# A change to a kernel

A Trainium2 kernel in raw Bass. Each change is traced through the code before it is run; then its result is given, and at the end why.

## The inputs

From the reference program:

~~~python
D_MODEL = 1024
BATCH = 1
SEQ = 512
DEPTH = 2
CTX_LEN = 256
GRID_W = 64
MIX_W = D_MODEL
FOURIER_W = MIX_W // 4
FOURIER_GROUPS = 4
FOURIER_GD = FOURIER_W // FOURIER_GROUPS
POOL_W = MIX_W // 4
POOL_WINDOWS = (2, 4, 8, 16)
POOL_GD = POOL_W // len(POOL_WINDOWS)
ATTN_W = MIX_W - FOURIER_W - POOL_W
QK_DIM = 64
V_DIM = 2 * QK_DIM
N_HEADS = ATTN_W // V_DIM
QK_W = N_HEADS * 2 * QK_DIM
Q_BLOCK = 128
ROPE_THETA = 10000.0
EPS = 1e-6
A_OFF = 0
B_OFF = A_OFF + FOURIER_W
Q_OFF = B_OFF + POOL_W
K_OFF = Q_OFF + QK_W
V_OFF = K_OFF + QK_W
G_OFF = V_OFF + ATTN_W
IN_W = G_OFF + MIX_W
HEAD_DIM = 128
RET_HEADS = D_MODEL // (2 * HEAD_DIM)
RET_DK = HEAD_DIM
RET_DV = HEAD_DIM
HGRN_HEADS = D_MODEL // (2 * HEAD_DIM)
HGRN_DK = HEAD_DIM
HGRN_DV = HEAD_DIM
RET_WIDTH = RET_HEADS * RET_DV
HGRN_WIDTH = HGRN_HEADS * HGRN_DV
MIX_WIDTH = RET_WIDTH + HGRN_WIDTH
RET_QK_W = RET_HEADS * RET_DK
HGRN_QK_W = HGRN_HEADS * HGRN_DK
IN_COLS = sum(SPLIT_SIZES)
D_FF = 2816
def setup_inputs(seed=0):
    out = dict(first_inputs(seed))
    for name, value in second_inputs(seed + 1).items():
        if name != "x":
            out[name + "_2"] = value
    return out
def setup_inputs(seed=0):
    import zlib
    import numpy as np
    out = dict(_drawn_inputs(seed))
    spreads = {}
    factors = {'norm_g': 3.99,
     'qk_norm_g': 8.0,
     'lam_vecs': 4.487,
     'subln_g': 7.383,
     'ret_norm_w_2': 26.189,
     'hgrn_norm_w_2': 27.146,
     'hgrn_lb_logits_2': 8.0,
     'norm1_w_2': 6.784,
     'norm2_w_2': 7.677,
     'ada_b_2': 3.791,
     'conv_b_2': 47.022,
     'final_norm_w_2': 7.33}
    for name, (base, spread) in spreads.items():
        noise = np.random.default_rng([zlib.crc32(name.encode()), seed]).standard_normal(out[name].shape)
        drawn = base * np.exp(spread * noise) if base else spread * noise
        out[name] = jnp.asarray(drawn.astype(out[name].dtype))
    for name, factor in factors.items():
        out[name] = (out[name] * factor).astype(out[name].dtype)
    return out
~~~

## The kernel

This version passes the check below. Parts that the changes do not touch are left out, as marked.

~~~python
import math
from collections import namedtuple
import numpy as np
import concourse.bass as bass
from concourse import mybir
F32 = mybir.dt.float32
F32R = mybir.dt.float32r
BF16 = mybir.dt.bfloat16
I32 = mybir.dt.int32
ALU = mybir.AluOpType
ACT = mybir.ActivationFunctionType
AX = mybir.AxisListType.X
P = 128
D = 1024
KT = D // P
TX = 512
TC = 256
TA = TX + TC
EPS = 1e-6
GRID_W = 64
QK = 64
HEADS = 4
FF = 2816
FFH = FF // P // 2
# ... lines 25 to 33 stand in the diff
VALUE_AT = (0, 1, 2, 3, 5, 8, 11, 14)
GATE_AT = (4, 6, 7, 9, 10, 12, 16, 17)
TILE_A, TILE_B, TILE_Q, TILE_K, TILE_V, TILE_G = 0, 2, 4, 8, 12, 16
RQ, RK, RV, RG, HQ, HF, HI, HG = range(0, 32, 4)
SH1, SC1, G1, SH2, SC2, G2 = range(0, 48, 8)
VECTORS = (("c", 8), ("c_ctx", 8), ("norm_g", 16), ("b_mod", 48), ("pool_scale", 4), ("subln_g", 2), ("qk_norm_g", 4),
           ("ret_norm_w_2", 8), ("hgrn_norm_w_2", 8), ("hgrn_lb_logits_2", 8), ("norm1_w_2", 16), ("norm2_w_2", 16),
           ("final_norm_w_2", 8), ("ada_b_2", 96), ("conv_b_2", 44), ("conv_w_2", 132))
def vector_places():
    at, places = 0, {}
    for name, n in VECTORS:
        places[name] = at
# ... lines 46 to 48 left out
def lay_out(inputs):
# ... lines 50 to 57 left out
    blocks = np.zeros((P, 2, 2, 2, P), np.float32)
    for which, name in enumerate(("w_pool", "w_fourier")):
# ... lines 60 to 70 left out
def tables():
# ... lines 72 to 75 left out
    half = np.kron(np.eye(2), np.ones((QK, QK)))
# ... lines 77 to 87 left out
    square = ["ident", "ones", "ones_half", "rot_axial", "dft_c", "dft_ns"]
# ... lines 89 to 124 left out
    for half in LEVELS:
        mask = (k_ // (2 * half) == q_ // (2 * half)) & (k_ // half % 2 == 0)
        masks.append(mask.reshape(P, -1, 2 * half)[:, :, half:].reshape(P, -1))
    out["level_masks"] = np.concatenate(masks, 1).astype(np.int32)
    out["inv_count"] = inv_counts(TX).astype(f4)
    return out
# ... lines 131 to 144 stand in the diff
    qk_summed qk_rooted qk_inverted k_widened k_spread k_scaled qk_turned qk_roped v_turned v_copied
    gate_curved
    a_prepared_a a_prepared_v a_prepared_g a_cleared a_padded scored biased exped p_combined p_turned p_moved headed head_stored
# ... lines 148 to 161 left out
QUERIES = (TA // P, TX // P)
OUTS = (2, 1)
SPAN = (TA, TX)
def unit(l, h, q):
    return l * HEADS * QUERIES[0] + h * QUERIES[l] + q
class Kernel:
    def __init__(self, nc, dram):
# ... lines 169 to 177 stand in the diff
        self.vector_steps = self.scalar_steps = 0
        self.col, self.columns = VECTOR_PLACES
        self.place_shared()
# ... lines 181 to 184 left out
    def place(self, name, shape, dt=F32, at=None):
        size = 4
        for n in shape[1:]:
            size *= n
        t = self.nc.alloc_sbuf_tensor_at(name, shape, dt, offset=self.top if at is None else at)
        if at is None:
            self.top += (size + 31) // 32 * 32
        return t
    def place_shared(self):
        self.top = 16640
# ... lines 195 to 198 left out
        self.cols = self.place("cols", [P, self.columns])
        self.mod1 = self.place("mod1", [P, 2, 2, 24])
        self.mod2 = self.place("mod2", [P, 96])
        self.act_c = self.place("act_c", [P, 16])
        self.eps = self.place("eps", [P, 1])
        self.small = self.place("small", [P, 64])
        self.roots = self.place("inverse_roots", [P, 48])
        self.ssq = self.place("summed_squares", [P, TA])
        self.lower = self.top
        self.ps = self.nc.alloc_psum_tensor("ps", [P, 8, 512], F32)
    def place_first(self):
# ... lines 210 to 219 stand in the diff
                      [self.place(f"w_lo_first{j}", [P, D], F32R, at=raw + 4096 * j) for j in range(3)])]
        self.rope = self.place("rope", [P, 2, TX])
        self.wblk = self.place("group_weights", [P, 2, 2, 2, P])
        self.norm_gain = self.place("norm_gain", [P, 2, 2, 8])
        room = self.top
        self.proj = self.place("proj", [P, 18, TA])
        self.proj_r = self.place("proj_rounded", [P, 18, TA], F32R, at=room)
        self.mod_chunks = [self.place(f"first_mod{c}", [P, KT, MOD_COLS], at=room + c * 4 * KT * MOD_COLS)
                           for c in range(MOD_SLOTS)]
        self.f_bx = self.place("f_bx", [P, 2, 2, TX], at=room + 7 * 3072)
        width, spare = TX + 32, room + 10 * 3072
        self.pool_pad = self.place("pool_pad", [P, 3, width], at=spare)
        self.pool_mean = self.place("pool_mean", [P, 2, TA], at=spare + 12 * width)
        self.inv_count = self.place("inv_count", [P, 2, TX], at=spare + 12 * width + 6144)
        scratch = self.top
        self.a_q = [self.place(f"a_q{m}", [P, TA], F32R) for m in (0, 1)]
# ... lines 236 to 243 stand in the diff
        self.square = self.place("square", [P, TA], at=scratch + 6 * 3072)
# ... lines 245 to 253 stand in the diff
        stats = self.place("attention_stats", [P, 176])
        self.k_roots, self.q_scales = stats[:, 0:12], stats[:, 12:108].rearrange("p (h s n) -> p h s n", h=HEADS, s=2)
# ... lines 256 to 258 left out
        self.q_roots = self.roots[:, 0:12]
        assert self.top <= 229344, self.top
    def place_second(self):
        self.top = self.lower
        ring = []
        for kind, dt in (("raw", F32), ("hi", F32R), ("lo", F32R)):
# ... lines 265 to 295 left out
        self.square2 = self.place("square_second", [P, TX], at=gates + 12288)
# ... lines 297 to 301 left out
        for tag, at in (("mixer", gates), ("ffn", gates + 16384)):
# ... lines 303 to 308 left out
    def modulation(self, l, first, n=1):
# ... lines 310 to 312 left out
    def column(self, name, k=0, n=1):
        return self.cols[:, self.col[name] + k:self.col[name] + k + n]
    def weight_tile(self, name, l, n, first=0, k=KT):
        return self.dram[name][l].rearrange("(k p) n -> p k n", p=P)[:, first:first + k, n * P:(n + 1) * P]
    def plan_tiles(self):
# ... lines 318 to 322 left out
        def add(stage, n, k, ring, source, pair, parts, evac):
            self.stage_tiles.setdefault(stage, []).append(len(self.tiles))
            self.tiles.append(Tile(stage, n, k, ring, source, pair, parts, evac))
# ... lines 326 to 368 left out
        self.split, splits, at = [], [0, 0], {}
# ... lines 370 to 377 left out
        for u, t in enumerate(self.tiles):
            i = inside[t.stage] = inside.get(t.stage, -1) + 1
            if t.ring == 0:
                slot = u % 3
                raw, hi, lo = self.ring[0]
# ... lines 383 to 386 left out
            else:
# ... lines 388 to 391 left out
                raw, hi, lo = self.ring[1]
# ... lines 393 to 403 left out
        first, skips = {"in2": (0, (10, 20)), "out2": (1, ()), "ffn": (0, (20, 21))}[stage[0]]
# ... lines 405 to 410 left out
        done, turns, landed, last = 0, {}, [0, 0], {}
# ... lines 412 to 452 left out
def settle_vector(k, instruction):
    instruction.then_inc(k.sem.vector_step, 1)
    k.vector_steps += 1
    k.nc.vector.wait_ge(k.sem.vector_step, k.vector_steps)
# ... lines 457 to 461 left out
def round_tile(k, u):
    raw, hi, _ = k.buffers[u]
    k.nc.scalar.wait_ge(*k.landed[u])
    if k.round_after[u]:
        k.nc.scalar.wait_ge(*k.round_after[u])
    k.nc.scalar.activation(hi, raw, ACT.Copy).then_inc(k.sem.weight_rounded, 1)
def split_tile(k, u):
    if k.split[u][0] is not k.sem.weight_split:
        return
    raw, hi, lo = k.buffers[u]
# ... lines 472 to 474 left out
    k.nc.gpsimd.tensor_tensor(lo, raw, hi.bitcast(F32), ALU.subtract).then_inc(k.sem.weight_split, 1)
def split_tile_vector(k, u):
    if k.split[u][0] is not k.sem.weight_split_v:
        return
    raw, hi, lo = k.buffers[u]
# ... lines 480 to 482 left out
    k.nc.vector.tensor_tensor(lo, raw, hi.bitcast(F32), ALU.subtract).then_inc(k.sem.weight_split_v, 1)
# ... lines 484 to 486 left out
    bank, first, count = t.parts[p]
# ... lines 488 to 507 left out
    bank, first, count = t.parts[p]
# ... lines 509 to 535 left out
def linear_sync(k, stage, first=0):
# ... lines 537 to 553 left out
def early_tensor(k, call):
# ... lines 555 to 559 left out
    for step in range(KT + lags[-1]):
# ... lines 561 to 563 left out
        if step == EARLY_SUMS[call]:
# ... lines 565 to 567 left out
            last.then_inc(s.norm_summed, 1)
        if step == EARLY_SPREAD[call]:
            tensor.wait_ge(s.norm_inverted, call + 1)
            for q in range(4):
                over = k.roots[:, q:q + 1].broadcast_to([P, P])
                last = tensor.transpose(spread_roots(k, TX)[:, q * P:(q + 1) * P], over, k.ident)
            last.then_inc(s.norm_spread, 1)
    tensor.wait_ge(s.bias_reduced, biases + 3)
    for n in range(3):
        last = tensor.matmul(k.ps[:, 2, 4 + n:5 + n], k.bias_sums[:, n, :], k.ones[:, 0:1], start=True, stop=True)
# ... lines 578 to 582 left out
def early_row_scalar(k, call, stage, n):
# ... lines 584 to 589 left out
    scalar.activation(k.h2[0][:, n, :], x, ACT.Copy, scale=gain[:, n:n + 1]).then_inc(s.early_high, 1)
def early_add_vector(k, call, n):
# ... lines 592 to 595 left out
    vector.tensor_tensor(k.ssq[:, X_], k.ssq[:, X_], k.early_squares[n % 2][:, :], ALU.add).then_inc(s.early_summed, 1)
# ... lines 597 to 603 left out
    at = early(call)[1] + n
# ... lines 605 to 609 left out
        last = scalar.activation(k.bias_products[n % 2][:, cut], k.buffers[u][0][:, cut], ACT.Copy, scale=shift[:, q:q + 1])
# ... lines 611 to 618 left out
def early_norm_scalar(k, call, stage):
# ... lines 620 to 641 left out
    scalar.activation(k.ssq[:, X_], spread_roots(k, TX), ACT.Copy).then_inc(s.early_moved, 1)
    scalar.wait_ge(s.bias_summed, biases // 3 + 1)
    scalar.activation(k.early_bias, k.ps[:, 2, 4:7], ACT.Copy).then_inc(s.bias_ready, 1)
    round_tile(k, own[5])
def early_norm_vector(k, call):
# ... lines 647 to 655 left out
    vector.wait_ge(s.norm_spread, call + 1)
    for turn in range(KT + 2):
        if turn < KT:
            if turn >= 3:
                vector.wait_ge(s.h_low_v, EARLIER_LOWS + rows + turn - 2)
            vector.scalar_tensor_tensor(k.norm_tmp2[turn % 3][:, :], k.xT[:, turn, X_], gain[:, turn:turn + 1],
                                        spread_roots(k, TX), ALU.mult, ALU.mult).then_inc(s.normed, 1)
# ... lines 663 to 672 left out
    for n in range(3):
# ... lines 674 to 677 left out
        vector.tensor_tensor(product, product, k.ssq[:, X_], ALU.mult).then_inc(s.early_scaled, 1)
# ... lines 679 to 684 left out
def linear_gpsimd(k, stage, then, first=0):
# ... lines 686 to 695 left out
    own, first = k.stage_tiles[stage], 0 if call is None else 3
# ... lines 697 to 751 left out
def scalar_load_condition(k, place, v, which, done=0):
# ... lines 753 to 756 left out
def silu_conditions(k, place, earlier, rows):
    k.nc.scalar.wait_ge(k.sem.condition_landed, 16 * (earlier + len(rows)))
    for v in rows:
        row = k.mod_places[place][0][:, v, :]
        k.nc.scalar.activation(row, row, ACT.Silu).then_inc(k.sem.condition_ready, 1)
def add_squares(k, x, cut, square, n, apart=True):
    vector = k.nc.vector
    squared = vector.tensor_tensor(square, x, x, ALU.mult)
    if n == KT - 1 and apart:
        squared.then_inc(k.sem.last_squared, 1)
# ... lines 767 to 769 left out
    if n == (KT - 2 if apart else KT - 1):
        added.then_inc(k.sem.squares_summed, 1)
    else:
        settle_vector(k, added)
def norm_sums(k, call):
    if call == 0:
        return [k.ps[:, 6, 0:6]]
    if call in EARLY_CALLS:
        return [k.ps[:, 2, 0:4]]
    return [k.ps[:, 4:8, 0], k.ps[:, 4:6, 1]] if call == 1 else [k.ps[:, 2:6, 0]]
def spread_roots(k, t):
    return k.banks(4, t) if t > TX else k.banks(6, t)
def norm_tensor(k, call, t):
    s, tensor = k.sem, k.nc.tensor
    sums = [part[:, q:q + 1] for part in norm_sums(k, call) for q in range(part.shape[1])]
# ... lines 785 to 803 stand in the diff
        over = k.roots[:, q:q + 1].broadcast_to([P, P])
        last = tensor.transpose(spread_roots(k, t)[:, q * P:(q + 1) * P], over, k.ident)
    last.then_inc(s.norm_spread, 1)
# ... lines 807 to 814 left out
def norm_invert(k, call, t):
    vector, roots = k.nc.vector, k.roots[:, 0:t // P]
    vector.wait_ge(k.sem.norm_rooted, call + 1)
    vector.reciprocal(roots, roots).then_inc(k.sem.norm_inverted, 1)
def norm_root(k, call, t):
    scalar = k.nc.scalar
    scalar.activation(k.small[:, 60:61], k.eps[:, 0:1], ACT.Sqrt)
    scalar.wait_ge(k.sem.norm_summed, call + 1)
    at = 0
    for part in norm_sums(k, call):
        n = part.shape[1]
        last = scalar.activation(k.roots[:, at:at + n], part, ACT.Sqrt, bias=k.eps[:, 0:1], scale=1.0 / D)
        at += n
    last.then_inc(k.sem.norm_rooted, 1)
def first_rows_vector(k):
    s, vector, segments = k.sem, k.nc.vector, first_norm_segments(k, 0)
    rstd = spread_roots(k, TA)
    vector.wait_ge(s.norm_spread, 1)
# ... lines 833 to 837 left out
        for first, count, gain, _ in segments:
# ... lines 839 to 842 left out
        for n, (first, count, _, shift) in enumerate(segments):
# ... lines 844 to 855 left out
    rest(KT - 2)
    rest(KT - 1)
# ... lines 858 to 865 stand in the diff
            scalar.activation(k.h_hi[:, q, cut], k.norm_tmp[q % 3][:, cut], ACT.Identity, bias=shift[:, q:q + 1]).then_inc(
                s.h_high, 1)
# ... lines 868 to 871 left out
def norm_vector(k, call, t, segments, tmp, h, pair):
    s, vector = k.sem, k.nc.vector
    norm_invert(k, call, t)
    vector.wait_ge(s.norm_spread, call + 1)
# ... lines 876 to 888 left out
        for first, count, gain, shift in segments:
# ... lines 890 to 908 left out
def norm_scalar(k, call, t, segments, tmp, pair, gains=None, third=None):
# ... lines 910 to 917 left out
        for first, count, gain, shift in segments:
# ... lines 919 to 924 left out
def norm_gpsimd(k, call, t, h, pair, third=None):
# ... lines 926 to 977 left out
        both = len(k.tiles[u].parts) == 2
# ... lines 979 to 1047 left out
    n, tensor, (first, length, g) = k.sem, k.nc.tensor, pool_parts(l)[m]
# ... lines 1049 to 1053 left out
    n, tensor, at, own = k.sem, k.nc.tensor, HEADS * l + h, k.stage_tiles["in", l]
# ... lines 1055 to 1096 left out
    n, tensor, at = k.sem, k.nc.tensor, unit(l, h, j)
    first, count = keys_of(j)
# ... lines 1099 to 1111 left out
    for m, bank, column, b, w in SCORE_PIECES[j >= TX // P]:
        out, keys = k.ps[:, bank, column:column + w], slice(first + b, first + b + w)
        tensor.matmul(out, k.a_q[m][:, cut], k.a_khi[m][:, keys], start=True, stop=False)
        last = tensor.matmul(out, k.a_qz[:, at % 2, m, :], k.proj_r[:, 4 + 3 * h, keys], start=False, stop=True)
# ... lines 1116 to 1121 left out
        at, (first, count) = unit(l, h, j), keys_of(j)
# ... lines 1123 to 1131 left out
        at, (first, count) = unit(l, h, j), keys_of(j)
# ... lines 1133 to 1150 left out
        at = s - spread
# ... lines 1152 to 1163 left out
        at = 6 * (h % 2) + c
        last = tensor.matmul(k.ps[:, 7, at:at + 1], k.head_sq[h % 2][:, c * P:(c + 1) * P], k.ones[:, 0:1], start=True,
                             stop=True)
    last.then_inc(n.head_summed, 1)
def spread_first_head(k, l, h, p, bank):
    n, tensor, (first, count) = k.sem, k.nc.tensor, LENGTHS[l][p]
# ... lines 1170 to 1173 left out
        at = 6 * (h % 2) + first // P + c
        last = tensor.transpose(k.ps[:, bank, c * P:(c + 1) * P], k.head_roots[:, at:at + 1].broadcast_to([P, P]), k.ident)
# ... lines 1176 to 1212 left out
    bank, first, count = t.parts[p]
# ... lines 1214 to 1226 left out
        at = HEADS * l + h
# ... lines 1228 to 1272 left out
def pool_scalar(k, l, m):
    if m >= 2 * parts_of(l):
        return
    n, scalar, (first, length, g) = k.sem, k.nc.scalar, pool_parts(l)[m]
    scalar.wait_ge(n.pool_product, 4 * l + m + 1)
    scalar.activation(place_of(k, 2 + g, slice(first, first + length)), k.ps[:, (2, 5, 6, 3)[m], 0:length], ACT.Copy,
                      scale=k.column("pool_scale", 2 * l + g)).then_inc(n.pool_stored, 1)
def rope_scalar(k, l, h, r):
    n, scalar, at = k.sem, k.nc.scalar, HEADS * l + h
    if r in (0, 5):
# ... lines 1283 to 1285 left out
        scalar.activation((k.k_roots, k.q_roots)[j][:, 0:count], k.ps[:, 7, 0:count], ACT.Sqrt, bias=k.eps[:, 0:1],
                          scale=1.0 / QK).then_inc(n.qk_rooted, 1)
    if r == 1:
        scalar.wait_ge(n.qk_inverted, 2 * at + 1)
        scalar.activation(k.head_sq[0][:, :].rearrange("p (a o) -> p a o", o=QK),
                          k.k_roots.rearrange("p (a o) -> p a o", o=1).broadcast_to([P, 2 * TA // P, QK]),
                          ACT.Copy).then_inc(n.k_widened, 1)
    if r in (7, 8):
        j = r - 7
        scalar.wait_ge(n.v_turned, 2 * at + j + 1)
        scalar.activation(value_blocks(k, h)[:, 4 * j:4 + 2 * j, :],
                          k.ps[:, 7, 0:(4, 2)[j] * P].rearrange("p (c n) -> p c n", n=P), ACT.Copy).then_inc(n.v_copied, 1)
def prepare_scalar(k, l, h, r):
    n, scalar, at = k.sem, k.nc.scalar, HEADS * l + h
    if r == 0:
# ... lines 1301 to 1305 left out
        for m in (0, 1):
            scalar.activation(k.a_khi[m][HALVES[1 - m], :], key_place(k, h)[HALVES[m], :], ACT.Copy).then_inc(
                n.a_prepared_a, 1)
    if r == 1:
        scalar.wait_ge(n.qk_roped, 2 * at + 2)
        for m in (0, 1):
            scalar.activation(k.a_q[m][HALVES[m], 0:SPAN[l]], query_place(k, h)[HALVES[m], 0:SPAN[l]], ACT.Copy).then_inc(
                n.a_prepared_a, 1)
def pad_scalar(k, l, h, j):
    n, scalar, at = k.sem, k.nc.scalar, unit(l, h, j)
# ... lines 1316 to 1321 left out
    for m in (0, 1):
        scalar.activation(k.a_qz[HALVES[m], at % 2, m, :], k.a_q[m][HALVES[m], j * P:(j + 1) * P], ACT.Copy).then_inc(
# ... lines 1324 to 1329 left out
        last = vector.tensor_scalar(k.a_qz[other, :, m, :], k.squares[other, 0:2, :], 0.0, None, ALU.mult)
# ... lines 1331 to 1333 left out
def attention_scalar(k, l, s):
    n, scalar = k.sem, k.nc.scalar
    for h, j in scored_at(l, s - 5):
        at = unit(l, h, j)
        scalar.wait_ge(n.headed, at + 1)
        scalar.activation(query_place(k, h, slice(j * P, (j + 1) * P)), k.ps[:, 6, 2 * P:3 * P], ACT.Copy).then_inc(
            n.head_stored, 1)
    for h, j in scored_at(l, s - 4):
        at, (first, count) = unit(l, h, j), keys_of(j)
# ... lines 1343 to 1345 left out
        scalar.activation(k.a_pt[:, first // P:(first + count) // P, :],
                          k.banks(5, count).rearrange("p (c n) -> p c n", n=P), ACT.Copy).then_inc(n.p_moved, 1)
    for h, j in scored_at(l, s - 1):
        at, (first, count) = unit(l, h, j), keys_of(j)
# ... lines 1350 to 1376 left out
def root_first_heads(k, l, g):
    n, scalar = k.sem, k.nc.scalar
    scalar.wait_ge(n.head_varied, first_groups(l) + g + 1)
    roots = roots_of_group(k, g)
    scalar.activation(roots, roots, ACT.Sqrt).then_inc(n.head_rooted, 1)
def roots_of_group(k, g):
    return k.head_roots[:, (0, 0, 6)[g]:(12, 6, 12)[g]]
def round_row(k, l, row):
    n, scalar, t = k.sem, k.nc.scalar, SPAN[l]
    scalar.wait_ge(n.row_gated, KT * l + row + 1)
    scalar.activation(k.proj_r[:, GATE_AT[row], 0:t], k.proj[:, VALUE_AT[row], 0:t], ACT.Copy).then_inc(n.row_high, 1)
# ... lines 1388 to 1422 left out
    bank, first, count = k.tiles[u].parts[p]
    vector.wait_ge(n.gate_curved, KT * parts_of(0) * l + parts_of(l) * (i - 16) + p + 1)
    place = place_of(k, GATE_AT[i - 16], slice(first, first + count))
    vector.scalar_tensor_tensor(place, place, 1.0, k.ps[:, bank, 0:count], ALU.add, ALU.mult).then_inc(n.evacuated_v, 1)
def pool_vector(k, l, m):
# ... lines 1428 to 1430 left out
    first, length, g = pool_parts(l)[m]
    cut, edge = slice(first, first + length), 16
    low, high, whole = slice(0, 64), slice(64, P), slice(0, P)
# ... lines 1434 to 1448 left out
    for rows, src in ((low, 1), (high, 2)):
        blocks = lambda x: x.rearrange("p (c n) -> p c n", n=P)
# ... lines 1451 to 1455 left out
        last = vector.tensor_tensor(mean[rows, g, cut], mean[rows, g, cut], pad[rows, 0, edge:edge + length], ALU.subtract)
# ... lines 1457 to 1460 left out
    n, vector, at = k.sem, k.nc.vector, HEADS * l + h
# ... lines 1462 to 1474 left out
        place, sines = (key_place, query_place)[j](k, h, X_), k.ssq[:, X_]
# ... lines 1476 to 1483 left out
        first, count = LENGTHS[0][j]
        place = key_place(k, h, slice(first, first + count))
# ... lines 1486 to 1489 left out
    n, vector, at, t = k.sem, k.nc.vector, HEADS * l + h, SPAN[l]
# ... lines 1491 to 1514 left out
    n, vector, at = k.sem, k.nc.vector, unit(l, h, j)
# ... lines 1516 to 1522 left out
    n, vector, at = k.sem, k.nc.vector, unit(l, h, j)
# ... lines 1524 to 1539 left out
        at = s - spread
        if 0 <= at < parts_of(l) * len(heads):
            scale_first_head(k, l, heads[at // parts_of(l)], at % parts_of(l), 7)
def vary_first_heads(k, l, g, heads):
    n, vector, blocks = k.sem, k.nc.vector, SPAN[l] // P
    vector.wait_ge(n.head_summed, HEADS * l + heads[-1] + 1)
    for h in heads:
        totals, at = k.first_sums[:, h, 0:blocks], 6 * (h % 2)
        settle_vector(k, vector.scalar_tensor_tensor(k.head_eps[:, at:at + blocks], totals, EPS, totals, ALU.mult, ALU.mult))
        last = vector.scalar_tensor_tensor(k.head_roots[:, at:at + blocks], k.ps[:, 7, at:at + blocks], 1.0 / P,
                                           k.head_eps[:, at:at + blocks], ALU.mult, ALU.add)
    last.then_inc(n.head_varied, 1)
def invert_first_heads(k, l, g):
    n, vector, roots = k.sem, k.nc.vector, roots_of_group(k, g)
    vector.wait_ge(n.head_rooted, first_groups(l) + g + 1)
    vector.reciprocal(roots, roots).then_inc(n.head_inverted, 1)
def scale_first_head(k, l, h, p, bank):
    n, vector, (first, count) = k.sem, k.nc.vector, LENGTHS[l][p]
    vector.wait_ge(n.head_spread, spread_place(l, h, p) + 1)
    value = query_place(k, h, slice(first, first + count))
    vector.scalar_tensor_tensor(value, value, k.small[:, 8 + l:9 + l], k.ps[:, bank, 0:count], ALU.mult, ALU.mult).then_inc(
# ... lines 1561 to 1612 left out
def first_out_vector(k, l):
# ... lines 1614 to 1618 left out
    settle_vector(k, k.nc.vector.memset(k.ssq[:, 0:SPAN[l]], 0.0))
    linear_vector(k, ("out", l), first_residual(k, l),
                  (lambda: layer_vectors(k, 0, 0)) if l else lambda: later_norm_gain(k))
def first_out_gpsimd(k, l):
# ... lines 1623 to 1625 left out
    for i, u in enumerate(own):
        load_chunks(k, ("out", l), i)
        if i and (l == 0 or i < KT - 1):
# ... lines 1629 to 1657 stand in the diff
    k.nc.sync.dma_start(k.mod_chunks[j][:, :, :], source).then_inc(k.first_mod_landed[j], 16)
# ... lines 1659 to 1709 stand in the diff
    vector.memset(k.eps[:, :], EPS).then_inc(s.eps_set, 1)
    settle_vector(k, vector.memset(k.ssq[:, :], 0.0))
    for q in range(KT):
        vector.wait_ge(s.start_squared, q + 1)
        if q:
            vector.wait_ge(s.start_added, q)
# ... lines 1716 to 1733 stand in the diff
    conditions, _, products = k.mod_places[0]
    vector.wait_ge(s.condition_ready, 2)
    vector.wait_ge(k.sum_landed[m], 16)
    for v in (0, 1):
        if m or v:
            vector.wait_ge(s.start_summed, 2 * m + v)
# ... lines 1740 to 1745 stand in the diff
    scalar.activation(k.small[:, 2:6], k.small[:, 2:6], ACT.Exp).then_inc(k.sem.lam_exp, 1)
def lam_vector(k):
    s, vector = k.sem, k.nc.vector
    vector.wait_ge(s.lam_exp, 1)
    for l in range(2):
        init = 0.8 - 0.6 * math.exp(-0.3 * l)
        last = vector.scalar_tensor_tensor(k.small[:, l:l + 1], k.small[:, 2 * l + 3:2 * l + 4], -init,
                                           k.small[:, 2 * l + 2:2 * l + 3], ALU.add, ALU.subtract)
# ... lines 1754 to 1757 left out
def first_norm_gain(k, l, first, n):
    s, vector = k.sem, k.nc.vector
    for v in range(2):
        vector.scalar_tensor_tensor(k.norm_gain[:, l, v, first:first + n], k.mod1[:, l, v, 8 + first:8 + first + n], 1.0,
                                    k.column("norm_g", 8 * l + first, n), ALU.add, ALU.mult).then_inc(s.norm_gain_ready, 1)
def later_norm_gain(k):
    k.nc.vector.wait_ge(k.sem.mod_done, k.chunks_done["out", 0])
    first_norm_gain(k, 1, 0, KT)
    k.nc.vector.wait_ge(k.sem.norm_gain_ready, 6)
def first_sync(k, l):
    s, sync, own = k.sem, k.nc.sync, k.stage_tiles["in", l]
    for i, u in enumerate(own):
        if l or i > 1:
            load_tile(k, u)
        if i == 3:
            sync.wait_ge(s.weight_used, own[0] + 1)
            sync.dma_start(k.dft_x[:, :, :, :], k.dram["dft_x"]).then_inc(s.tables_landed, 16)
            sync.dma_start(k.dft_ctx[:, :, :, :], k.dram["dft_ctx"]).then_inc(s.tables_landed, 16)
            sync.dma_start(k.inv_count[:, :, :], k.dram["inv_count"]).then_inc(s.tables_landed, 16)
# ... lines 1777 to 1779 left out
        for v, (bank, first, count) in enumerate(t.parts):
# ... lines 1781 to 1793 left out
        last = vector.tensor_tensor(e[:, 4 * l:4 * l + 4], lg[:, 4 * l:4 * l + 4], mx, ALU.subtract)
# ... lines 1795 to 1799 left out
        last = vector.tensor_tensor(e[:, 4 * l:4 * l + 4], e[:, 4 * l:4 * l + 4], tot, ALU.mult)
# ... lines 1801 to 1804 left out
def bounds_scalar(k):
    scalar = k.nc.scalar
    scalar.wait_ge(k.sem.bound_max, 1)
    scalar.activation(k.small[:, 16:24], k.small[:, 16:24], ACT.Exp).then_inc(k.sem.bound_exp, 1)
def layer_vectors(k, l, j):
    s, vector = k.sem, k.nc.vector
    vector.wait_ge(s.mod_done, k.chunks_done[((("out", 1), ("in2", 0)), (("ffn", 0, 1), ("in2", 1)))[l][j]])
    vector.scalar_tensor_tensor(k.gains2[:, 8 * j:8 * j + 8], k.modulation(l, (SC1, SC2)[j], 8), 1.0,
                                k.column(("norm1_w_2", "norm2_w_2")[j], 8 * l, 8), ALU.add, ALU.mult).then_inc(
# ... lines 1814 to 1820 left out
def second_start_sync(k):
# ... lines 1822 to 1826 left out
    sync.dma_start(k.rope2[:, :, :], k.dram["rope_half"]).then_inc(s.second_tables_landed, 16)
    sync.dma_start(k.decay[:, :, :], k.dram["decay"]).then_inc(s.second_tables_landed, 16)
    for j, mask in enumerate(k.masks):
        n = min(TC, P + QK * len(LEVELS) - TC * j)
        sync.dma_start(mask[:, 0:n], k.dram["level_masks"][:, TC * j:TC * j + n]).then_inc(s.second_tables_landed, 16)
# ... lines 1832 to 1862 left out
    s, tensor, own, at = k.sem, k.nc.tensor, k.stage_tiles["in2", l], HEADS * l
# ... lines 1864 to 1911 left out
    s, tensor, at = k.sem, k.nc.tensor, HEADS * l
    if 9 <= i < 16:
        j = i - 9
        half, bank = LEVELS[j], level_bank(j)
# ... lines 1916 to 1979 left out
        last = tensor.matmul(k.ps[:, 2, 4 * n + q:4 * n + q + 1], square_place(k, n)[:, q * P:(q + 1) * P], k.ones[:, 0:1],
                             start=True, stop=True)
# ... lines 1982 to 1988 left out
        last = tensor.transpose(k.ps[:, 3 + n % 3, q * P:(q + 1) * P],
                                k.roots[:, 4 * n + q:4 * n + q + 1].broadcast_to([P, P]), k.ident)
# ... lines 1991 to 2018 left out
    t, at = k.tiles[u], HEADS * l
# ... lines 2020 to 2024 left out
        last = scalar.activation(k.key[:, cut], product, ACT.Sigmoid, scale=-1.0)
# ... lines 2026 to 2044 left out
def mixer_scalar_products(k, l, i):
    s, scalar, at = k.sem, k.nc.scalar, HEADS * l
    if 9 <= i < 13:
        h = i - 9
        scalar.wait_ge(s.g_v_turned, at + h + 1)
        scalar.activation(k.g_v[:, h, :, :].rearrange("p c n -> p (c n)"), k.ps[:, 6 + h % 2, :], ACT.Copy).then_inc(
            s.g_v_copied, 1)
    if i == 17:
        scalar.wait_ge(s.g_near, l + 1)
        scalar.activation(k.near[:, :], k.banks(4, 1024), ACT.Copy).then_inc(s.g_near_in, 1)
    if i == 18:
        scalar.wait_ge(s.g_far, l + 1)
        scalar.activation(k.f[:, :], k.banks(2, G_COLS), ACT.Copy).then_inc(s.g_far_in, 1)
    if i in (19, 20):
        for h in ((0, 1), (2, 3))[i - 19]:
            scalar.wait_ge(s.g_combined, at + h + 1)
            scalar.activation(k.g_q[:, h * TX:(h + 1) * TX], k.ps[:, 2 + h, :], ACT.Copy).then_inc(s.g_stored, 1)
# ... lines 2062 to 2064 left out
    if i in (15, 18, 21, 24):
        scalar.wait_ge(s.r_v_turned, at + (i - 15) // 3 + 1)
        scalar.activation(k.r_v[:, :, :].rearrange("p c n -> p (c n)"), k.ps[:, 6, :], ACT.Copy).then_inc(s.r_v_copied, 1)
    if i in (17, 20, 23, 26):
        r = (i - 17) // 3
        scalar.wait_ge(s.r_combined, at + r + 1)
        scalar.activation(k.r_out[:, r, :], k.ps[:, 6, :], ACT.Copy).then_inc(s.r_stored, 1)
# ... lines 2072 to 2094 left out
def round_head(k, l, n):
    s, scalar = k.sem, k.nc.scalar
    scalar.wait_ge(s.m_gated, 8 * l + GATE_ORDER.index(n) + 1)
    scalar.activation(k.mixed[0][:, head_row(n), :], head_value(k, n), ACT.Copy).then_inc(s.m_high, 1)
# ... lines 2099 to 2103 left out
def mixer_vector(k, l):
# ... lines 2105 to 2107 left out
    for i in range(len(own)):
# ... lines 2109 to 2128 left out
        if i in (23, 27):
            group = (23, 27).index(i)
            vector.wait_ge(s.m_rooted, 2 * l + group + 1)
            roots = k.roots[:, 16 * group:16 * group + 16]
            vector.reciprocal(roots, roots).then_inc(s.m_inverted, 1)
# ... lines 2134 to 2177 left out
def grow_far(k, l):
# ... lines 2179 to 2184 left out
    vector.tensor_tensor(keys[:, :, 0:P], keys[:, :, 0:P], f[:, :, 2 * P - 1:].broadcast_to(shape), ALU.mult).then_inc(
        s.g_far_grown, 1)
def rotate(k, l, r, j):
    s, vector, own = k.sem, k.nc.vector, k.stage_tiles["in2", l]
    raw, to = ((k.r_out[:, r, :], k.r_q), (k.raw_k[r % 2][:, :], k.r_k))[j]
# ... lines 2190 to 2227 left out
def ffn_scalar(k, l, half):
    s, scalar = k.sem, k.nc.scalar
    own = k.stage_tiles["ffn", l, half]
    def evacuate(u):
# ... lines 2232 to 2234 left out
        if u % 2 == 0:
# ... lines 2236 to 2238 left out
            scalar.activation(k.conv[:, :], product, ACT.Identity, bias=k.column("conv_b_2", 22 * l + half * FFH + i),
                              scale=k.column("conv_w_2", 66 * l + 44 + half * FFH + i)).then_inc(s.conv_linear, 1)
        else:
            scalar.wait_ge(*k.evacuated[u - 1])
            scalar.activation(k.conv[:, :], k.conv[:, :], ACT.Silu).then_inc(s.conv_silu, 1)
# ... lines 2244 to 2269 left out
def final_vector(k):
    s, vector = k.sem, k.nc.vector
    vector.wait_ge(s.norm_spread, 7)
    for q in range(KT):
        vector.scalar_tensor_tensor(k.final_y[:, q, :], k.xT[:, q, X_], k.column("final_norm_w_2", q), spread_roots(k, TX),
                                    ALU.mult, ALU.mult).then_inc(s.final_scaled, 1)
def final_sync(k):
    s, sync = k.sem, k.nc.sync
    for q in range(0, KT, 2):
        sync.wait_ge(s.final_scaled, q + 2)
        sync.dma_start(k.dram["out"][:, q:q + 2, :], k.final_y[:, q:q + 2, :]).then_inc(s.out_stored, 16)
    sync.wait_ge(s.out_stored, 16 * KT // 2)
# ... lines 2282 to 2292 stand in the diff
        if l == 0:
            norm_tensor(k, 2, TX)
# ... lines 2295 to 2299 left out
    norm_tensor(k, 6, TX)
def vector_program(k):
    vector = k.nc.vector
    start_vector(k)
    for l in range(2):
        t = SPAN[l]
        if l:
# ... lines 2307 to 2312 stand in the diff
        first_out_vector(k, l)
    for l in range(2):
# ... lines 2315 to 2319 left out
        settle_vector(k, vector.memset(k.ssq[:, X_], 0.0))
# ... lines 2321 to 2333 left out
def scalar_program(k):
    start_scalar(k)
    def later_gains(half):
        k.nc.scalar.wait_ge(k.sem.norm_gain_ready, 6)
# ... lines 2338 to 2400 left out
def kernel(**inputs):
# ... lines 2402 to 2405 left out
    dram = {k: nc.dram_tensor(f"in_{k}", v.shape, mybir.dt.from_np(v.dtype), kind="ExternalInput").ap()
            for k, v in arrays.items()}
    dram["out"] = nc.dram_tensor("out", (P, KT, TX), F32, kind="ExternalOutput").ap()
# ... lines 2409 to 2416 left out
~~~

## The check

Each version is built for the chip and then run in the instruction-level simulator with its race detector on. The run must end, and the outputs must be finite and agree with the reference within bounds. A version can fail by a data race, a semaphore race, a deadlock, NaN or inf, wrong values, a read of memory that it has not written, or a refusal by the build. The simulator fills memory that was never written with NaN and refuses most reads of bytes that still belong to an earlier tile.

## Change 1, to the kernel above

~~~diff
--- before.py
+++ after.py
@@ -25,9 +25,10 @@
 LEVELS = (1, 2, 4, 8, 16, 32, 64)
 SLOT = FFH * P
 MOD_COLS = 512
-MOD_ORDER = (0, 2)
-MOD_SLOTS = 2
-MOD_SUMS = (4, 12, 5, 13, 6, 14, 7, 15)
+MOD_ORDER = (0, 2, 1)
+MOD_SLOTS = 3
+MOD_BLOCKS = MOD_COLS // P
+MOD_SUMS = (12, 13, 14, 15)
 X_, C_ = slice(0, TX), slice(TX, TA)
 HALVES = (slice(0, QK), slice(QK, P))
 LENGTHS = (((0, TX), (TX, TC)), ((0, TX),))
@@ -131,14 +132,14 @@
 SIGNALS = """
     consts_landed columns_landed x_landed0 x_landed1 rope_landed lam_landed group_weights_landed tables_landed
     second_tables_landed out_stored
-    first_mod_landed0 first_mod_landed1
-    sum_landed0 sum_landed1 sum_landed2 sum_landed3 sum_landed4 sum_landed5 sum_landed6 sum_landed7 start_summed start_squared start_added
+    first_mod_landed0 first_mod_landed1 first_mod_landed2
+    sum_landed0 sum_landed1 sum_landed2 sum_landed3 start_summed start_squared start_added
     condition_landed condition_ready
     weight_landed0 weight_landed1 weight_landed2 second_landed0 second_landed1 second_landed2 weight_rounded weight_split weight_split_v x_used weight_used evacuated_a evacuated_v
     mod_landed0 mod_landed1 mod_done
     vector_step scalar_step
     eps_set conditions_ready lam_dots lam_exp lam_ready
-    first_mod_product first_mod_copied first_mod_turned norm_gain_ready
+    first_mod_product norm_gain_ready
     squares_summed last_squared norm_summed norm_rooted norm_inverted norm_spread normed modulated h_high h_low_v h_low_g
     f_fold f_folded f_turned f_copied f_mixed f_moved f_product f_stored
     pool_mean pool_product pool_stored
@@ -169,9 +170,8 @@
         self.nc, self.dram = nc, dram
         self.sem = Signals(*(nc.alloc_semaphore(name) for name in SIGNALS))
         s = self.sem
-        self.first_mod_landed = (s.first_mod_landed0, s.first_mod_landed1)
-        self.sum_landed = (s.sum_landed0, s.sum_landed1, s.sum_landed2, s.sum_landed3, s.sum_landed4, s.sum_landed5,
-                           s.sum_landed6, s.sum_landed7)
+        self.first_mod_landed = (s.first_mod_landed0, s.first_mod_landed1, s.first_mod_landed2)
+        self.sum_landed = (s.sum_landed0, s.sum_landed1, s.sum_landed2, s.sum_landed3)
         self.weight_landed = ((s.weight_landed0, s.weight_landed1, s.weight_landed2),
                               (s.second_landed0, s.second_landed1, s.second_landed2))
         self.mod_landed = (s.mod_landed0, s.mod_landed1)
@@ -210,10 +210,6 @@
         low = self.lower
         self.h_hi = self.place("h_hi", [P, KT, TA], F32R)
         self.h_lo = self.place("h_lo", [P, KT, TA], F32R)
-        self.lamv = self.place("lamv", [P, 2, 4, QK], at=low + 8192)
-        self.lam_products = self.place("lam_products", [P, 2, 2, QK], at=low + 12288)
-        self.first_mod_rows = [self.place(f"first_mod_rows{b}", [P, MOD_COLS], at=low + 14336 + 2048 * b)
-                               for b in (0, 1)]
         raw = self.top
         self.ring = [([self.place(f"w_raw_first{j}", [P, D]) for j in range(3)],
                       [self.place(f"w_hi_first{j}", [P, D], F32R) for j in (0, 1)],
@@ -236,8 +232,7 @@
         self.a_khi = [self.place(f"a_khi{m}", [P, TA], F32R) for m in (0, 1)]
         self.a_p = [[self.place(f"a_p{b}{m}", [P, TA]) for m in (0, 1)] for b in (0, 1)]
         self.a_pt = self.place("a_pt", [P, TA // P, P])
-        places = (raw + 8192, *(room + 4 * MOD_SLOTS * KT * MOD_COLS + 4096 * b for b in range(5)),
-                  scratch + 6 * 3072, scratch + 6 * 3072 + 4096)
+        places = (scratch + 3 * 3072, scratch + 3 * 3072 + 4096, scratch + 6 * 3072, scratch + 6 * 3072 + 4096)
         self.start_rows = [self.place(f"start_mod_rows{m}", [P, D], at=at) for m, at in enumerate(places)]
         self.norm_tmp = [self.place(f"norm_tmp{b}", [P, TA], at=scratch + b * 3072) for b in range(3)]
         self.norm_h = [self.place(f"norm_h{b}", [P, TA], at=scratch + (3 + b) * 3072) for b in range(3)]
@@ -245,9 +240,11 @@
         self.dft_x = self.place("dft_x", [P, 2, 4, FX], at=scratch)
         self.dft_ctx = self.place("dft_ctx", [P, 2, 2, FC], at=scratch + 16384)
         self.f_tok = self.place("f_tok", [P, TA // P, 2, P], at=scratch + 20480)
+        self.lam_products = self.place("lam_products", [P, 2, 2, QK], at=self.top)
         self.head_sq = [self.place(f"head_sq{j}", [P, TA]) for j in (0, 1)]
         self.conditions = self.place("conditions", [P, 2, D])
         self.a_qz = self.place("a_query_padded", [P, 2, 2, P], F32R, at=self.top)
+        self.lamv = self.place("lamv", [P, 2, 4, QK], at=self.top)
         self.f_cw = self.place("f_cw", [P, 2, 2, P])
         self.mod_places = [self.place_mods("in", room + 16 * 3072, 1, self.conditions),
                            self.place_mods("out", low + 40960, 1, self.conditions)]
@@ -785,19 +782,15 @@
     def add(q, squares, start, stop):
         return tensor.matmul(sums[q], squares[:, q * P:(q + 1) * P], k.ones[:, 0:1], start=start, stop=stop)
     tensor.wait_ge(s.squares_summed, 4 if call == 6 else call + 1)
-    if call == 0:
-        for q in range(6):
-            last = add(q, k.ssq, True, True)
-    else:
-        square = k.square if call == 1 else k.square2
-        for q in range(4):
-            add(q, k.ssq, True, False)
-        tensor.wait_ge(s.last_squared, 3 if call == 6 else call)
-        for q in range(4):
-            last = add(q, square, False, True)
-        for q in range(4, t // P):
-            add(q, k.ssq, True, False)
-            last = add(q, square, False, True)
+    square = k.square if call == 1 else k.square2
+    for q in range(4):
+        add(q, k.ssq, True, False)
+    tensor.wait_ge(s.last_squared, 3 if call == 6 else call)
+    for q in range(4):
+        last = add(q, square, False, True)
+    for q in range(4, t // P):
+        add(q, k.ssq, True, False)
+        last = add(q, square, False, True)
     last.then_inc(s.norm_summed, 1)
     tensor.wait_ge(s.norm_inverted, call + 1)
     for q in range(t // P):
@@ -858,8 +851,9 @@
 def first_rows_scalar(k):
     s, scalar, segments = k.sem, k.nc.scalar, first_norm_segments(k, 0)
     norm_root(k, 0, TA)
-    start_later_scalar(k)
     for q in range(KT):
+        if q in (1, 2):
+            round_tile(k, q - 1)
         for n, (first, count, _, shift) in enumerate(segments):
             cut = slice(first, first + count)
             scalar.wait_ge(s.normed, 2 * q + n + 1)
@@ -1629,29 +1623,27 @@
             split_tile(k, u + 1)
 def start_sync(k):
     s, sync, dram = k.sem, k.nc.sync, k.dram
+    sync.dma_start(k.cols[:, :], dram["columns"]).then_inc(s.columns_landed, 16)
     for half in (0, 1):
         rows = slice(half * KT // 2, (half + 1) * KT // 2)
         sync.dma_start(k.xT[:, rows, :], dram["tokens"][:, rows, :]).then_inc((s.x_landed0, s.x_landed1)[half], 16)
-    sync.dma_start(k.cols[:, :], dram["columns"]).then_inc(s.columns_landed, 16)
-    sync.dma_start(k.lamv[:, :, :, :].rearrange("p l a k -> p (l a k)"),
-                   dram["lam_vecs"].rearrange("l a k -> (l a k)").rearrange("(o n) -> o n", o=1).broadcast_to(
-                       [P, 512])).then_inc(s.lam_landed, 16)
+    load_first_chunk(k, 0)
     for v in (0, 1):
         load_condition(k, 0, v, v)
     load_start_rows(k, 0)
     load_start_rows(k, 1)
     sync.dma_start(k.squares[:, :, :], dram["squares"]).then_inc(s.consts_landed, 16)
-    load_first_chunk(k, 0)
+    load_first_chunk(k, 1)
     load_start_rows(k, 2)
     load_start_rows(k, 3)
-    load_first_chunk(k, 1)
-    for m in range(4, len(MOD_SUMS)):
-        load_start_rows(k, m)
+    load_first_chunk(k, 2)
     for u in (0, 1):
         load_tile(k, u)
+    sync.dma_start(k.lamv[:, :, :, :].rearrange("p l a k -> p (l a k)"),
+                   dram["lam_vecs"].rearrange("l a k -> (l a k)").rearrange("(o n) -> o n", o=1).broadcast_to(
+                       [P, 512])).then_inc(s.lam_landed, 16)
     sync.dma_start(k.rope[:, :, :], dram["rope_axial"]).then_inc(s.rope_landed, 16)
     sync.dma_start(k.wblk[:, :, :, :, :], dram["group_weights"]).then_inc(s.group_weights_landed, 16)
-    sync.wait_ge(s.start_summed, 2)
 def load_first_chunk(k, j):
     c = MOD_ORDER[j]
     source = k.dram["w_mod_first"].rearrange("(k p) n -> p k n", p=P)[:, :, c * MOD_COLS:(c + 1) * MOD_COLS]
@@ -1659,51 +1651,56 @@
 def load_start_rows(k, m):
     n = MOD_SUMS[m]
     k.nc.sync.dma_start(k.start_rows[m][:, :], k.dram["w_mod_turned"][0, n * P:(n + 1) * P, :]).then_inc(k.sum_landed[m], 16)
-def first_mod_tensor(k):
-    s, tensor, per = k.sem, k.nc.tensor, MOD_COLS // P
+def start_tensor(k):
+    s, tensor = k.sem, k.nc.tensor
     tensor.wait_ge(s.conditions_ready, 1)
-    for j in (0, 1):
-        tensor.wait_ge(k.first_mod_landed[j], 16)
+    first_mod_tensor(k, 0, range(MOD_BLOCKS))
+    tensor.wait_ge(s.consts_landed, 16)
+    tensor.wait_ge(s.squares_summed, 1)
+    for q in range(6):
+        last = tensor.matmul(norm_sums(k, 0)[0][:, q:q + 1], k.ssq[:, q * P:(q + 1) * P], k.ones[:, 0:1], start=True,
+                             stop=True)
+    last.then_inc(s.norm_summed, 1)
+    first_mod_tensor(k, 1, range(2))
+    tensor.wait_ge(s.norm_inverted, 1)
+    for q in range(6):
+        over = k.roots[:, q:q + 1].broadcast_to([P, P])
+        last = tensor.transpose(spread_roots(k, TA)[:, q * P:(q + 1) * P], over, k.ident)
+    last.then_inc(s.norm_spread, 1)
+    first_mod_tensor(k, 1, range(2, MOD_BLOCKS))
+    first_mod_tensor(k, 2, range(MOD_BLOCKS))
+def first_mod_sums(k, j):
+    return k.ps[:, (3, 7, 2)[j], 0:2 * MOD_BLOCKS]
+def first_mod_tensor(k, j, blocks):
+    s, tensor = k.sem, k.nc.tensor
+    tensor.wait_ge(k.first_mod_landed[j], 16)
+    for b in blocks:
         for q in range(KT):
-            last = tensor.matmul(k.ps[0:2, 2 + j, :], k.act_c[:, q:2 * KT:KT], k.mod_chunks[j][:, q, :],
+            last = tensor.matmul(first_mod_sums(k, j)[:, 2 * b:2 * b + 2], k.mod_chunks[j][:, q, b * P:(b + 1) * P], k.act_c[:, q:2 * KT:KT],
                                  start=(q == 0), stop=(q == KT - 1))
         last.then_inc(s.first_mod_product, 1)
-    for j in (0, 1):
-        tensor.wait_ge(s.first_mod_copied, j + 1)
-        for q in range(per):
-            at = 2 * (j * per + q)
-            last = tensor.matmul(k.ps[:, 7, at:at + 2], k.first_mod_rows[j][0:2, q * P:(q + 1) * P],
-                                 k.ident[0:2, 0:2], start=True, stop=True)
-        last.then_inc(s.first_mod_turned, 1)
 def first_mod_vector(k, half):
     s, vector = k.sem, k.nc.vector
-    if half == 0:
-        vector.wait_ge(s.first_mod_turned, 2)
+    for j in ((0, 1), (2,))[half]:
+        vector.wait_ge(s.first_mod_product, MOD_BLOCKS * (j + 1))
+        first = MOD_BLOCKS * MOD_ORDER[j]
         for v in (0, 1):
-            for which in (0, 1):
-                column = 8 * which + v
-                last = vector.tensor_tensor(k.mod1[:, 0, v, 8 * which:8 * which + 4], k.ps[:, 7, column:column + 8:2],
-                                            k.column("b_mod", 8 * which, 4), ALU.add)
-        settle_vector(k, last)
+            last = vector.tensor_tensor(k.mod1[:, 0, v, first:first + 4], first_mod_sums(k, j)[:, v::2],
+                                        k.column("b_mod", first, 4), ALU.add)
+    settle_vector(k, last)
     first_norm_gain(k, 0, 4 * half, 4)
     vector.wait_ge(s.norm_gain_ready, 2 * half + 2)
 def start_scalar(k):
     s, scalar = k.sem, k.nc.scalar
+    scalar.wait_ge(s.columns_landed, 16)
+    scalar.activation(k.act_c[:, :], k.column("c", 0, 16), ACT.Silu).then_inc(s.conditions_ready, 1)
     for q in range(KT):
         scalar.wait_ge((s.x_landed0, s.x_landed1)[q // 4], 16)
         if q >= 2:
             scalar.wait_ge(s.start_added, q - 1)
         scalar.activation(k.head_sq[q % 2][:, :], k.xT[:, q, :], ACT.Square).then_inc(s.start_squared, 1)
-    scalar.wait_ge(s.columns_landed, 16)
-    scalar.activation(k.act_c[:, :], k.column("c", 0, 16), ACT.Silu).then_inc(s.conditions_ready, 1)
     silu_conditions(k, 0, 0, (0, 1))
     scalar.wait_ge(s.eps_set, 1)
-def start_later_scalar(k):
-    s, scalar = k.sem, k.nc.scalar
-    for j in (0, 1):
-        scalar.wait_ge(s.first_mod_product, j + 1)
-        scalar.activation(k.first_mod_rows[j][0:2, :], k.ps[0:2, 2 + j, :], ACT.Copy).then_inc(s.first_mod_copied, 1)
-        round_tile(k, j)
 def start_vector(k):
     s, vector = k.sem, k.nc.vector
     init = [0.8 - 0.6 * math.exp(-0.3 * l) for l in range(2)]
@@ -1716,18 +1713,14 @@
         vector.tensor_tensor(k.ssq[:, :], k.ssq[:, :], k.head_sq[q % 2][:, :], ALU.add).then_inc(s.start_added, 1)
     vector.wait_ge(s.start_added, KT)
     vector.tensor_copy(k.small[:, 61:62], k.eps[:, :]).then_inc(s.squares_summed, 1)
-    vector.wait_ge(s.lam_landed, 16)
-    settle_vector(k, vector.tensor_tensor(k.lam_products[:, :, :, :], k.lamv[:, :, 0:4:2, :], k.lamv[:, :, 1:4:2, :],
-                                          ALU.mult))
-    vector.tensor_reduce(k.small[:, 2:6], k.lam_products[:, :, :, :].rearrange("p l a k -> p (l a) k"), AX, ALU.add).then_inc(
-        s.lam_dots, 1)
     vector.wait_ge(s.columns_landed, 16)
     for l in range(2):
         vector.tensor_scalar(k.small[:, 8 + l:9 + l], k.column("subln_g", l), 1.0 - init[l], None, ALU.mult)
     sum_start_rows(k, 0)
+    sum_start_rows(k, 1)
     norm_invert(k, 0, TA)
-    for m in range(1, len(MOD_SUMS)):
-        sum_start_rows(k, m)
+    sum_start_rows(k, 2)
+    sum_start_rows(k, 3)
     vector.wait_ge(s.start_summed, 2 * len(MOD_SUMS))
 def sum_start_rows(k, m):
     s, vector, n = k.sem, k.nc.vector, MOD_SUMS[m]
@@ -1740,6 +1733,13 @@
         vector.tensor_tensor_reduce(out=products[:, :], in0=k.start_rows[m][:, :], in1=conditions[:, v, :], scale=1.0,
                                     scalar=k.column("b_mod", n), op0=ALU.mult, op1=ALU.add,
                                     accum_out=k.mod1[:, 0, v, n:n + 1]).then_inc(s.start_summed, 1)
+def lam_dots_vector(k):
+    s, vector = k.sem, k.nc.vector
+    vector.wait_ge(s.lam_landed, 16)
+    settle_vector(k, vector.tensor_tensor(k.lam_products[:, :, :, :], k.lamv[:, :, 0:4:2, :], k.lamv[:, :, 1:4:2, :],
+                                          ALU.mult))
+    vector.tensor_reduce(k.small[:, 2:6], k.lam_products[:, :, :, :].rearrange("p l a k -> p (l a) k"), AX, ALU.add).then_inc(
+        s.lam_dots, 1)
 def lam_scalar(k):
     scalar = k.nc.scalar
     scalar.wait_ge(k.sem.lam_dots, 1)
@@ -2282,11 +2282,10 @@
 def first_tile(k, stage):
     return k.stage_tiles[stage][0]
 def tensor_program(k):
-    k.nc.tensor.wait_ge(k.sem.consts_landed, 16)
+    start_tensor(k)
     for l in range(2):
-        norm_tensor(k, l, TA)
-        if l == 0:
-            first_mod_tensor(k)
+        if l:
+            norm_tensor(k, l, TA)
         first_tensor(k, l, norm_ready(k, 1) if l else first_rows_ready(k))
         first_out_tensor(k, l)
     for l in range(2):
@@ -2307,6 +2306,7 @@
             norm_vector(k, 1, TA, first_norm_segments(k, 1), k.norm_tmp, k.norm_h, (k.h_hi, k.h_lo))
         else:
             first_rows_vector(k)
+            lam_dots_vector(k)
             bounds_vector(k)
             lam_vector(k)
         first_vector(k, l)
~~~

### Trace

1. Hunks in order.
- Constants: `MOD_ORDER` gains chunk 1, `MOD_SLOTS` is 3, `MOD_SUMS` shrinks to 12..15.
- Signals: `first_mod_landed2` is added; `sum_landed4..7`, `first_mod_copied` and `first_mod_turned` are removed.
- SBUF: `lamv`, `lam_products` and `start_rows` move; `first_mod_rows` goes.
- `norm_tensor`: the call 0 branch goes.
- `first_rows_scalar`: rounding of tiles 0 and 1 moves inside the row loop.
- `start_sync`: loads are reordered and the final `start_summed` wait goes.
- `start_tensor` is new, and products go to PSUM banks 3, 7 and 2 with 128 output partitions. `first_mod_vector` reads them.
- Scalar and vector starts: Silu moves first, the lambda dots move after the rows.

2. Modulation coverage. `MOD_ORDER` 0, 2, 1 with 512 columns gives tiles 0-3, 8-11 and 4-7. `first = MOD_BLOCKS * MOD_ORDER[j]` gives 0, 8, 4. The sums cover 12, 13, 14, 15. Shift 0-7 and scale 8-15 are each written once. Half 0 gains need 8-11, from j=1. Half 1 gains need 12-15, and `start_vector` ends on `start_summed` 8 = 2*4, four rows times two conditions. The counts agree.

3. Matmul shapes. The stationary operand is `mod_chunks[j][:, q, b*P:(b+1)*P]`, 128 by 128. The moving operand is `act_c[:, q:16:8]`, 128 by 2, columns q and q+8, that is c and c_ctx. The output is [128, 2] at columns 2b, 2b+1. `first_mod_sums(k, j)[:, v::2]` reads v, v+2, v+4, v+6, one per block, four values against `b_mod[first:first+4]`. Both operands are F32 in SBUF and the output is F32 in PSUM, which is legal.

4. Does `start=True` of block 1 damage block 0 in the same bank? The Trainium skill's PSUM page says that the first matmul of a group clears bits over the bank, not data, and that only groups still open suffer. Block 0 has had all eight q before block 1 starts, and between the two halves of chunk 1 only banks 4 and 5 (spread, 768 columns) are written. Finished sums stay intact.

5. Product counts. Each block increments `first_mod_product` once: 4 after chunk 0, 8 after chunk 1, 12 after chunk 2. Half 0 waits for 4 and 8, half 1 for 12. TensorE alone increments it, and matmuls complete in program order, so the thresholds name the right blocks.

6. Bank neighbours. Sums are in 3, 7, 2; norm sums in bank 6; spread in 4 and 5. While vector reads bank 3 or 7 (after 8), tensor writes bank 2. While vector reads bank 2 in half 1, tensor can have entered `first_tensor`. Could tile 0 write bank 2 then? The banks in `plan_tiles` are left out. A single tile cannot finish before row 7, whose gain follows half 1, so only the tile or tiles opened first matter. This stays an unseen point.

7. Start deadlock by hand. Scalar: columns, Silu, eight squares paced by `start_added`, condition Silus, `eps_set`, then `norm_root` waits `norm_summed` 1. Vector: eps, squares, `squares_summed`, rows 0 and 1 (need `condition_ready` 2, given before `norm_root`), then `norm_invert`. Tensor: chunk 0, consts, `squares_summed`, sums, blocks 0-1 of chunk 1, `norm_inverted`, spread, rest. Every wait points to something issued earlier on the other queue. The sync queue issues the chunk loads without a printed wait among them. No cycle.

8. Chunk memory. Three slots of 4*8*512 = 16384 bytes end at room+49152, exactly where `place_mods("in", room + 16 * 3072, ...)` starts. Slot 2 (32768..49152) lies under `inv_count` (43392..47488). That load waits `weight_used` of tile 0, incremented after chunk 2's matmuls on the in-order TensorE. Evacuations into `proj` also follow tile matmuls.

9. Start rows. They sit at scratch+9216..17408 (under `norm_h`) and scratch+18432..26624 (under `square`, `a_p`, `a_pt`). The vector waits `start_summed` 8 before any row work, and `dft_x`, `dft_ctx` wait `weight_used`. Nothing lies in the raw ring now, so the removed `sync.wait_ge(s.start_summed, 2)`, which protected raw+8192 from tile 2, has nothing left to protect.

10. `lamv` is 2*4*64*4 = 2048 bytes, the same bytes as `a_qz` and `f_cw` (2*2*128*4 = 2048), after `conditions`. It does not raise `top`. Is `f_cw` or `a_qz` written before `lam_dots_vector` has read? The zeroing of `a_qz` is vector work in attention, later on the queue. The `f_cw` writer is left out; if it is vector in the first stage it comes after the dots, if scalar it depends on its place after `lam_scalar`.

11. `lam_products` (1024 bytes) overlays `head_sq0`. The squares' last reads are covered by `vector.wait_ge(s.start_added, KT)`. The dots finish before `lam_vector` passes `lam_exp`, which follows `lam_dots`; `k_widened` waits `qk_inverted`, a later vector increment. Its first reader, the reduce, follows `settle_vector`.

12. Can scalar hang in `lam_scalar` waiting for dots now produced after the rows? Its call is left out. `bounds_scalar` waits for `bound_max`, which the vector already gave only after `first_rows_vector`; a `lam_scalar` beside it is safe, and dots come before `bounds_vector`, so either order works. A call before `first_rows_scalar` would hang, and nothing printed shows one.

13. Rounding at q=1 and q=2. Row 0's `h_high` needs only `normed` 1 and 2, so tile 0 is rounded after one row. Tensor needs both rows and tile, and no printed vector wait in the first rows asks for `weight_rounded`. The count order 1, 2 is kept.

14. Half 1 shifts 4-7: scalar reads `shift[:, q]` after `normed` 2q+n+1. The loop that calls half 1 is left out, but scales 12-15 already needed it before row 4, and the write is settled before `first_norm_gain`.

15. Weighing. No printed line fails. The riskiest access is vector reading bank 2 in half 1 while tiles run, followed by `lamv` under `f_cw`. The nearest closing lines are `vector.wait_ge(s.first_mod_product, MOD_BLOCKS * (j + 1))`, which orders the read after its writes, and the dots standing ahead of `first_vector`. The forecast is a pass, with a data race as the main remaining risk.

Verdict before the run: it passes the check (chance of passing: 82 in 100).

### Result

The version passed the check. It also gave the right result on a Trainium2 chip.

## Why change 1 passed

A near version failed with a data race:

~~~text
PsumBankConflict: PSUM bank conflict (core 0): DVE READ(ps) and the earlier PE WRITE(ps) both use PSUM bank 3, partitions 0-31, and nothing orders them: the earlier instruction is PE instruction #70 and engine DVE is only synchronized with PE instructions through #60.
Prior Instruction I-1172 :  PE Matmult out=[dt.float32@ps_set+1550:[[4096, 128], [1, 2]]] in=[dt.float32@act_c_54_set+1:[[16, 128], [8, 2]], dt.float32@first_mod1_75_set+896:[[4096, 128], [1, 128]]] start_tensor_calc=False stop_tensor_calc=False tile_size=(128, 128) tile_position=(0, 0) 
[cut]
~~~

From that version to this one:

~~~diff
--- before.py
+++ after.py
@@ -1671,5 +1671,5 @@
     first_mod_tensor(k, 2, range(MOD_BLOCKS))
 def first_mod_sums(k, j):
-    return k.ps[:, (3, 3, 2)[j], 8 * (j % 2):8 * (j % 2) + 2 * MOD_BLOCKS]
+    return k.ps[:, (3, 7, 2)[j], 0:2 * MOD_BLOCKS]
 def first_mod_tensor(k, j, blocks):
     s, tensor = k.sem, k.nc.tensor
~~~

The easiest place to break is vector reading finished sums while TensorE still writes later ones. `first_mod_vector` reads chunk 0 after `first_mod_product` 4, while TensorE may be on the last blocks of chunk 1. `return k.ps[:, (3, 7, 2)[j], 0:2 * MOD_BLOCKS]` keeps this legal: chunk 0 is in bank 3, chunk 1 in 7, chunk 2 in 2.

The near version put chunks 0 and 1 both in bank 3, at columns 0-7 and 8-15. Its message names the writer at 1550 = 3*512 + 14, so bank 3, column 14, with chunk offset 896 = 512 + 384: chunk 1, block 3, q=1. Issue order agrees: 32 products of chunk 0, 6 sums, 16 products, 6 transposes make 60, so #60 is the last transpose before `norm_spread`, and #70 is the tenth product after it. The DVE read is likely chunk 0's add; the message does not print it. Waiting for 4 orders that read after chunk 0 but not against chunk 1.

The deciding rule, from the message and the Trainium skill's PSUM page, is that two engines may not use one bank and quadrant unordered, even at disjoint columns. On a chip that page gives `PSUM_COLLISION` for accesses that meet; no chip run of the near version is shown.

The trace in hindsight. Step 6 decided it by separating the banks, but holds the one false count: "While vector reads bank 3 or 7 (after 8), tensor writes bank 2". Bank 3 is read after 4, `MOD_BLOCKS * (j + 1)` with j=0, so TensorE may then still be writing bank 7. That is the pair that made the near version fail, and the trace missed it. Step 15 ranks bank 2 first, yet the line it quotes orders that read only after its own writes, not against later tiles. Steps 6, 10, 12 and 14 rested partly on left-out lines. The simulator pass settles that no race or hang was found in bank 2, `f_cw` or `lam_scalar`; the chip run gave the right result. The byte totals in steps 8 to 11 recount correctly.

To carry over. When partial matmul results are read by another engine while later chunks are still being produced, list for each read the exact count its wait requires and the banks the matmuls beyond that count write; disjoint columns of one bank and quadrant are not enough.
